# Two-layer transformer with three attention branches and routed mixture of experts

A Trainium2 kernel in raw Bass, and a series of changes to it. Each change is traced through the code, then its result is given.

The kernel normalises 512 tokens and runs a two-trip layer loop: three attention branches, a gated sum, a second norm, a router, 32 experts and a closing norm. The tensor engine fills eight PSUM banks, the scalar and vector engines read them, and GpSimd does small arithmetic and issues the row DMAs. Each token row is scattered into fixed 80-row expert blocks of `x_rows`; 16 pair turns process two experts each and store to `y_rows`, and `overflow` handles extra blocks in a runtime loop. Ordering is explicit: each `Signal` counts ticks per scope ("pre", "layer", "pair", "tail", "post", "over"), and `value` turns a scope, a layer and a turn into a semaphore target. A key with no tick yields a target of 0.

## The inputs

The reference program's inputs, by name, type and shape:

~~~text
x: float32 [1, 512, 1024]
positions: int32 [1, 512]
ln_in_g: float32 [1024]
ln_in_b: float32 [1024]
w_in: float32 [2, 1024, 8012]
b_forget: float32 [2, 8]
diff_lam: float32 [2, 4, 64]
diff_norm_g: float32 [2, 128]
w_br: float32 [2, 3, 512, 1024]
w_o: float32 [2, 1024, 1024]
ln1_g: float32 [2, 1024]
ln1_b: float32 [2, 1024]
w_router: float32 [1024, 32]
b_router: float32 [32]
w_gate: float32 [2, 32, 1024, 512]
w_up: float32 [2, 32, 1024, 512]
w_down: float32 [2, 32, 512, 1024]
ln2_g: float32 [2, 1024]
ln2_b: float32 [2, 1024]
~~~

## The kernel

This version passes the check below. Parts that the changes do not touch are left out, as marked.

~~~python
import math
from contextlib import ExitStack
import numpy as np
import concourse.bass as bass
from concourse import mybir
ALU = mybir.AluOpType
ACT = mybir.ActivationFunctionType
AX = mybir.AxisListType
F32 = mybir.dt.float32
BF16 = mybir.dt.bfloat16
I32 = mybir.dt.int32
U32 = mybir.dt.uint32
P = 128
T = 512
NT = T // P
D = 1024
KD = D // P
DEPTH = 2
HD = 64
CHUNK = 64
EPS = 1e-5
ALPHA = (2 * DEPTH) ** 0.25
SCALE = HD ** -0.5
NEG = -1e30
TAKEN = -3e38
TOPK = 128
NEXP = 32
NGRP = 4
EPG = NEXP // NGRP
DE = 512
FE = DE // P
BW = 512
KB = BW // P
IDX_H = 4
W_IN = 8012
COL = dict(dq=0, dk=512, dv=1024, sq=1536, sk=2048, sv=2560, iq=3072, ik=3328, iw=3392,
           fq=3396, fk=3908, fv=4420, ff=4932, g=4940)
BRANCHES = ("f", "d", "s")
WBR = dict(d=0, s=1, f=2)
PAIRS = 4
NSTEP = PAIRS * NT
CAP = 80
NOV = (2 * T - 1) // CAP
OVQ = (T - 1) // CAP
NBLK = NEXP + NOV
NPAIR = NEXP // 2
RING = 6
PIECE = 4096
MAGIC = 12582912.0
PI_LO = 3.1415925
C1, C2 = 6.28125, 0.0019350051879882812
C3 = 2 * math.pi - C1 - C2
class Signal:
# ... lines 54 to 59 left out
    def tick(self, key=None, by=1):
        s = self.book.scope
        self.n[s] += by
        if key is not None:
            self.marks[key] = (s, self.n[s])
        return by
    def value(self, s, n, l, i):
        c = self.total
        layer = c["layer"] + self.turns * c["pair"] + c["tail"]
        if s == "pre":
            return n
        if s == "over":
            return i * c["over"] + (c["pre"] + n)
        if s == "layer":
            return l * layer + (c["pre"] + n)
        if s == "pair":
            return l * layer + i * c["pair"] + (c["pre"] + c["layer"] + n)
        if s == "tail":
            return l * layer + (c["pre"] + c["layer"] + self.turns * c["pair"] + n)
        return c["pre"] + DEPTH * layer + n
    def at(self, key, l=0, i=NPAIR - 1):
        s, n = self.marks.get(key, ("pre", 0))
        return self.value(s, n, l, i)
    def start(self, l=0, i=0):
        return self.value(self.book.scope if self.book.scope == "pair" else "layer", 0, l, i)
    def now(self, l=0, i=NPAIR - 1):
        return self.value(self.book.scope, self.n[self.book.scope], l, i)
class Book:
    def __init__(self):
        self.totals, self.marks, self.live, self.where, self.scope = {}, {}, {}, {}, "pre"
# ... lines 90 to 93 left out
class Bank:
    def __init__(self, book, b, tensor, full, read):
        self.t = tensor
        self.full = Signal(book, f"bank{b}", full)
        self.read = read
def trunk(nc, book, ins, out):
# ... lines 100 to 102 left out
    C = CAP
    x_rows = nc.dram_tensor("x_rows", [NBLK * C, D], F32).ap()
    y_rows = nc.dram_tensor("y_rows", [NBLK * C, D], F32).ap()
    with ExitStack() as ctx:
        def sb(name, shape, dt=F32):
            return ctx.enter_context(nc.sbuf_tensor(name, shape, dt))
        def signal(name, turns=NPAIR):
            return Signal(book, name, ctx.enter_context(nc.semaphore(name)), turns)
        ps = ctx.enter_context(nc.psum_tensor("ps", [P, 8, 512], F32))
        bank = [Bank(book, b, ps[:, b, :], ctx.enter_context(nc.semaphore(f"bank{b}_full")),
                     ctx.enter_context(nc.semaphore(f"bank{b}_read"))) for b in range(8)]
# ... lines 114 to 119 left out
        iota_e = cf[:, 4 * P:4 * P + NEXP]
        iota_g = cf[:, 4 * P + NEXP:4 * P + 2 * NEXP]
        c0 = 4 * P + 2 * NEXP
        inv_freq, sign_half, m_half = cf[:, c0:c0 + 1], cf[:, c0 + 1:c0 + 2], cf[:, c0 + 2:c0 + 3]
        pick = cf[0:8, c0 + 3:c0 + 11]
        identb, chunk_mask, causal_mask = (cb[:, i * P:(i + 1) * P] for i in range(3))
        zeros = sb("zeros", [P, NEXP])
        wr = sb("wr", [P, KD, NEXP])
        br = sb("br", [P, NEXP])
        w_ff = sb("w_ff", [P, KD, 8])
        b_f = sb("b_f", [8, 1])
        lamv = sb("lamv", [P, 4, HD])
        lamw = sb("lamw", [P, 8])
# ... lines 133 to 150 left out
        gate = [scr[:, 12288:12800], scr[:, 12800:13312]]
        prod = scr[:, 13312:13824]
        ptb = scr[:, 14336:16384].rearrange("p (n w) -> p n w", n=2)
        relu = [scr[:, 14336:14848], scr[:, 14848:15360]]
        ffx, ffe = scr[0:8, 15360:15872], scr[0:8, 15872:16384]
        score = {1: scr[:, 10240:10496], 2: scr[:, 10496:10880], 3: scr[:, 10880:11392]}
        zero_row = scr[:, 11264:12288]
        cT = scr[0:8, 9728:10240]
        keep = scr[:, 16384:17152].bitcast(BF16)
        cos, sin = scr[:, 17152:17664], scr[:, 17664:18176]
        onorm = [sb("onorm0", [P, P])[:, :], sb("onorm1", [P, P])[:, :]]
        ln_g, ln_b = scr[:, 4096:5120], scr[:, 5120:6144]
        xin = [scr[0:C, 0:1024], scr[0:C, 1024:2048]]
# ... lines 164 to 168 left out
        RT = 14336
# ... lines 170 to 200 left out
        rms_t = [small[:, 18:19], small[:, 19:20]]
        top8 = small[:, 24:32]
        lameps = small[:, 32:36]
        neg_lam = lamw[:, 0:1]
        gscale = lamw[:, 1:2]
        const_land = signal("const_land")
        idle = ctx.enter_context(nc.semaphore("idle"))
        x_land = signal("x_land")
        pos_land = signal("pos_land")
        zero_land = signal("zero_land")
        small_land = signal("small_land")
        ln_land = signal("ln_land")
        out_land = signal("out_land")
# ... lines 214 to 233 left out
        aff_ready = signal("aff_ready")
        hot_ready = signal("hot_ready")
        slot_ready = signal("slot_ready")
        scattered = signal("scattered")
        xin_land = [signal(f"xin_land{n}") for n in range(2)]
        y_stored = [signal(f"y_stored{n}") for n in range(2)]
        ysb_free = [signal(f"ysb_free{n}") for n in range(2)]
        got_land = [signal(f"got_land{n}") for n in range(2)]
        got_used = signal("got_used")
        sched_ready = signal("sched_ready")
        over_w = signal("over_w")
        over_x = signal("over_x")
        over_t = signal("over_t")
# ... lines 247 to 258 left out
        def cols(slot, k0=KD):
            return ring[:, slot, :].rearrange("p (k c) -> p k c", k=k0)
# ... lines 261 to 265 left out
        def width(t):
            return (t + 1) * P
        def tok(t):
            return slice(t * P, (t + 1) * P)
        with nc.Block() as block:
            def over_load(sp, one, j, b):
                sp.wait_ge(over_y.sem, over_y.value("over", 0, 0, b))
                alone(sp)
                e = sp.value_load(sched[0:1, bass.ds(j + 1, 1)], min_val=0, max_val=NEXP - 1)
                for s, w in enumerate((w_gate, w_up, w_down)):
                    src = w[one, bass.ds(e, 1)].rearrange("o q (k p) c -> p (o q k) c", p=P)
                    sp.dma_start(cols(s, FE if s == 2 else KD), src).then_inc(over_w.sem, over_w.tick(by=16))
                sp.wait_ge(over_y.sem, over_y.value("over", 1, 0, b))
                alone(sp)
            def alone(eng):
                eng.sem_inc(idle, 1)
            blocks_before = {}
            def count_blocks(eng):
                blocks_before[eng.engine] = eng.alloc_register("blocks_before_" + eng.engine.name)
                eng.reg_mov(blocks_before[eng.engine], 0)
            def overflow(eng, l, body):
                eng.wait_ge(sched_ready.sem, sched_ready.at("sched", l))
                alone(eng)
                n_over = eng.value_load(sched[0:1, 0:1], min_val=0, max_val=NOV)
                before = eng.snap(blocks_before[eng.engine], min_val=0, max_val=NOV * DEPTH)
                with eng.Fori(0, NOV) as j:
                    with eng.If(j < n_over):
                        book.scope = "over"
                        body(j, before + j)
                book.scope = "tail"
                eng.reg_add(blocks_before[eng.engine], blocks_before[eng.engine], n_over)
            @block.sync
            def _(sp):
                book.scope = "pre"
                for src, dst in ((c_f32, cf[:, :]), (c_bf16, cb[:, :]),
# ... lines 301 to 303 left out
                                 (ln_in_b.partition_broadcast(P), ln_b)):
                    sp.dma_start(dst, src).then_inc(const_land.sem, const_land.tick("all", 16))
                sp.dma_start(h[:, :, :], x[0].rearrange("(t p) d -> p t d", p=P)).then_inc(
                    x_land.sem, x_land.tick("all", 16))
# ... lines 308 to 363 left out
            def _(pe):
# ... lines 365 to 369 left out
                def filled(ins, b, key):
                    book.where[key] = b
                    ins.then_inc(bank[b].full.sem, bank[b].full.tick(key))
                def in_sbuf(b, key, l=0, i=NPAIR - 1):
                    pe.wait_ge(bank[b].read, bank[b].full.at(key, l, i))
                def transpose_h(key, l=0):
                    for t in range(NT):
                        pe.wait_ge(h_ready.sem, h_ready.at((key, t), l))
                        for half in range(2):
                            b = 2 * (t % 2) + half
                            free(b, l)
                            for k in range(4):
                                kd = 4 * half + k
                                ins = nc.tensor.transpose(bank[b].t[:, k * P:(k + 1) * P],
                                                          h[:, t, kd * P:(kd + 1) * P], ident)
                            filled(ins, b, (key, t, half))
# ... lines 386 to 454 left out
                def attention(br, l):
# ... lines 456 to 466 left out
                    def scores(n):
                        p, t = divmod(n, NT)
                        W = width(t)
# ... lines 470 to 566 left out
                def route(l):
                    transposed("ln1", l)
                    free(4, l)
                    for t in range(NT):
                        for k in range(KD):
                            ins = mm(bank[4].t[:, t * NEXP:(t + 1) * NEXP], hT[:, k, tok(t)], wr[:, k, :],
                                     start=(k == 0), stop=(k == KD - 1))
                    filled(ins, 4, "router")
                    pe.wait_ge(hot_ready.sem, hot_ready.at("hot", l))
                    free(5, l)
                    for t in range(NT + 1):
                        for u in range(min(t + 1, NT)):
                            ins = mm(bank[5].t[:, t * NEXP:(t + 1) * NEXP], tri if u == t else ones, both[:, u, :],
                                     start=(u == 0), stop=(u == min(t, NT - 1)))
                    filled(ins, 5, "rank")
# ... lines 582 to 602 left out
                    def rows(n):
                        pe.wait_ge(xin_land[n].sem, xin_land[n].start(l, i))
                        free(0, l, i)
                        free(1, l, i)
                        turn_rows(n, 0, lambda ins, half: filled(ins, half, ("x", n, half)))
# ... lines 608 to 628 left out
                def over_block(l, j, b):
                    pe.wait_ge(over_x.sem, over_x.value("over", 16, 0, b))
                    for half in range(2):
                        for k in range(4):
# ... lines 633 to 635 left out
                    ins.then_inc(over_t.sem, over_t.tick())
                    pe.wait_ge(over_w.sem, over_w.value("over", 48, 0, b))
                    pe.wait_ge(over_xT.sem, over_xT.value("over", 1, 0, b))
                    up(0, 0, 2, lambda ins: None)
                    up(0, 1, 3, lambda ins: ins.then_inc(over_gu.sem, over_gu.tick()))
                    pe.wait_ge(over_h.sem, over_h.value("over", 1, 0, b))
                    down(0, 2, 0, 6)
                    down(0, 2, 1, 7).then_inc(over_y.sem, over_y.tick())
                    pe.wait_ge(over_ye.sem, over_ye.value("over", 1, 0, b))
                book.scope = "pre"
                pe.wait_ge(const_land.sem, const_land.at("all"))
                transpose_h("ln0")
                for b in range(4, 8):
                    pe.sem_inc(bank[b].full.sem, bank[b].full.tick())
                    pe.sem_inc(bank[b].read, 1)
                pe.sem_inc(over_y.sem, over_y.tick())
                count_blocks(pe)
                with pe.Fori(0, DEPTH) as l:
                    book.scope = "layer"
                    for b in range(4):
                        pe.wait_ge(bank[b].read, bank[b].full.now(l))
                    index_logits(l)
                    forget_logits(l)
# ... lines 659 to 670 left out
                    for b in range(8):
                        pe.wait_ge(bank[b].read, bank[b].full.now(l))
                    overflow(pe, l, lambda j, b: over_block(l, j, b))
                    transpose_h("ln2", l)
            @block.scalar
            def _(act):
                rope_n = [0]
                def filled(b, key, l=0, i=NPAIR - 1):
                    act.wait_ge(bank[b].full.sem, bank[b].full.at(key, l, i))
                def in_sbuf(b, key, l=0, i=NPAIR - 1):
                    act.wait_ge(bank[b].read, bank[b].full.at(key, l, i))
                def copy(dst, b, src, scale=1.0):
                    nc.scalar.activation(dst, src, ACT.Copy, scale=scale).then_inc(bank[b].read, 1)
# ... lines 684 to 717 left out
                def attention(br, l):
                    for n in range(NSTEP + 4):
                        if n < NSTEP:
                            W = width(n % NT)
# ... lines 722 to 764 left out
                with act.Fori(0, DEPTH) as l:
# ... lines 766 to 781 left out
                    nc.scalar.activation(lamw[:, 4:6], lamw[:, 2:4], ACT.Exp).then_inc(lam_exp.sem, lam_exp.tick("lam"))
                    act.wait_ge(ffe_ready.sem, ffe_ready.at("ffe", l))
                    nc.scalar.activation(ffe, ffe, ACT.Exp).then_inc(act_seq.sem, act_seq.tick())
                    act.wait_ge(act_seq.sem, act_seq.now(l))
                    nc.scalar.activation(ffe, ffe, ACT.Ln, bias=1.0).then_inc(ffl_ready.sem, ffl_ready.tick("ffl"))
                    for br_ in BRANCHES:
# ... lines 788 to 792 left out
                    nc.scalar.activation(aff, bank[4].t[:, 0:P].rearrange("p (t e) -> p t e", e=NEXP),
                                         ACT.Sigmoid).then_inc(bank[4].read, 1)
                    with act.Fori(0, NPAIR) as i:
                        book.scope = "pair"
                        def rows(n):
                            filled(0, ("x", n, 0), l, i)
                            copy(xT[n][:, 0:4, :], 0, bank[0].t[:, 0:4 * C].rearrange("p (k c) -> p k c", c=C))
                        def silu(n):
                            b = 2 + 2 * n
                            filled(b, ("gu", n, 0), l, i)
                            nc.scalar.activation(act_g[n], bank[b].t[:, 0:FE * C].rearrange("p (k c) -> p k c", c=C),
                                                 ACT.Silu).then_inc(bank[b].read, 1)
                        def y_half(n):
                            filled(6, ("y", n, 0), l, i)
                            act.wait_ge(ysb_free[n].sem, ysb_free[n].start(l, i))
                            copy(ysb[n][:, 0:512], 6, bank[6].t[0:C, :])
                        rows(0)
                        silu(0)
                        rows(1)
                        y_half(0)
                        silu(1)
                        y_half(1)
                    book.scope = "tail"
                    def over_silu(j, b):
                        act.wait_ge(over_gu.sem, over_gu.value("over", 1, 0, b))
                        nc.scalar.activation(act_g[0], bank[2].t[:, 0:FE * C].rearrange("p (k c) -> p k c", c=C),
                                             ACT.Silu).then_inc(over_act.sem, over_act.tick())
# ... lines 820 to 822 left out
            def _(dve):
                V = nc.vector
                def link(ins, l=0, i=NPAIR - 1, key=None):
                    ins.then_inc(dve_seq.sem, dve_seq.tick(key))
                    dve.wait_ge(dve_seq.sem, dve_seq.now(l, i))
                def filled(b, key, l=0, i=NPAIR - 1):
                    dve.wait_ge(bank[b].full.sem, bank[b].full.at(key, l, i))
                def in_sbuf(b, key, l=0, i=NPAIR - 1):
                    dve.wait_ge(bank[b].read, bank[b].full.at(key, l, i))
                def layer_norm(key, l, source):
                    for t in range(NT):
                        source(t)
                        for half in range(2):
                            ins = V.bn_stats(stats[:, t, half, :], h[:, t, half * 512:(half + 1) * 512])
                            ins.then_inc(dve_seq.sem, dve_seq.tick())
                        dve.wait_ge(dve_seq.sem, dve_seq.now(l))
                        alone(dve)
                        V.bn_aggr(moments[:, t, :], stats[:, t, :, :]).then_inc(
                            moments_ready.sem, moments_ready.tick((key, t)))
                    if key != "ln0":
                        dve.wait_ge(ln_land.sem, ln_land.at(key, l))
                    for t in range(NT):
                        dve.wait_ge(rstd_ready.sem, rstd_ready.at((key, t), l))
                        link(V.tensor_scalar(h[:, t, :], h[:, t, :], moments[:, t, 0:1], rstd[:, t:t + 1],
                                             ALU.subtract, ALU.mult), l)
                        link(V.tensor_tensor(h[:, t, :], h[:, t, :], ln_g, ALU.mult), l)
                        V.tensor_tensor(h[:, t, :], h[:, t, :], ln_b, ALU.add).then_inc(
                            h_ready.sem, h_ready.tick((key, t)))
                def rope(r, key, src_key, dst, l):
                    zb = book.where.get(src_key, 0)
                    in_sbuf(zb, src_key, l)
                    V.tensor_tensor(r1, z[r % 2], cos, ALU.mult).then_inc(dve_seq.sem, dve_seq.tick())
                    b = 4 + r % 2
                    filled(b, ("rope", r), l)
                    V.tensor_tensor(r2, bank[b].t, sin, ALU.mult).then_inc(bank[b].read, 1)
                    dve.wait_ge(dve_seq.sem, dve_seq.now(l))
                    in_sbuf(b, ("rope", r), l)
                    V.tensor_tensor(dst, r1, r2, ALU.add).then_inc(roped.sem, roped.tick(("n", r)))
                    roped.marks[key] = roped.marks[("n", r)]
                    dve.wait_ge(roped.sem, roped.now(l))
                def index_scores(l):
                    m = 0
                    for t in range(1, NT):
                        W = width(t)
                        for hd in range(IDX_H):
                            in_sbuf(hd, ("logit", t, hd), l)
                            w1 = iw[:, t, hd:hd + 1]
                            if hd == 0:
                                ins = V.tensor_scalar(score[t], relu[m % 2][:, 0:W], w1, None, ALU.mult)
                            else:
                                ins = V.scalar_tensor_tensor(score[t], relu[m % 2][:, 0:W], w1, score[t], ALU.mult,
                                                             ALU.add)
                            link(ins, l, key=("weighed", m))
                            m += 1
                        link(V.tensor_tensor(score[t][:, t * P:W], score[t][:, t * P:W], chunk_mask, ALU.add), l)
                def forget_sums(l):
                    b = book.where.get("ff", 0)
                    filled(b, "ff", l)
                    dve.wait_ge(small_land.sem, small_land.at("all", l))
                    V.tensor_scalar(ffx, bank[b].t[0:8, :], b_f[:, 0:1], None, ALU.add).then_inc(bank[b].read, 1)
                    in_sbuf(b, "ff", l)
                    V.scalar_tensor_tensor(ffe, ffx, -1.0, ffx, ALU.mult, ALU.min).then_inc(
                        ffe_ready.sem, ffe_ready.tick("ffe"))
                    dve.wait_ge(ffl_ready.sem, ffl_ready.at("ffl", l))
                    link(V.scalar_tensor_tensor(ffx, ffx, 0.0, ffe, ALU.min, ALU.subtract), l)
                    V.tensor_tensor_scan(cT[:, :], zeros[0:8, 0:1].to_broadcast([8, T]), ffx, 0.0, ALU.add, ALU.add).then_inc(
                        cum_ready.sem, cum_ready.tick("cum"))
                def pick_keys(l):
                    for t in range(1, NT):
                        for _ in range(TOPK // 8):
                            alone(dve)
                            link(V.max(top8, score[t]), l)
                            alone(dve)
                            link(V.match_replace(score[t], top8, score[t], TAKEN), l)
                        V.tensor_scalar(keep[:, (t - 1) * T:(t - 1) * T + width(t)], score[t], 0.5 * TAKEN, NEG,
                                        ALU.is_gt, ALU.mult).then_inc(keep_ready.sem, keep_ready.tick("keep"))
                def lambdas(l):
                    dve.wait_ge(lam_exp.sem, lam_exp.at("lam", l))
                    link(V.tensor_tensor(lamw[:, 6:7], lamw[:, 5:6], lamw[:, 4:5], ALU.subtract), l)
                    V.tensor_tensor(neg_lam, lamw[:, 6:7], laminit[:, 0:1], ALU.subtract).then_inc(
                        dve_seq.sem, dve_seq.tick())
                    link(V.tensor_scalar(norm_g[:, :], norm_g[:, :], laminit[:, 1:2], None, ALU.mult), l)
                def attention(br, l):
                    def row_max(n):
                        W = width(n % NT)
# ... lines 908 to 912 left out
                    def normalise(n):
                        W = width(n % NT)
# ... lines 915 to 929 left out
                    def take_probs(n):
                        W = width(n % NT)
                        filled(5, ("pt", br, n, 1), l)
                        if n >= 2:
                            filled(6 + n % 2, ("o", br, n - 2), l)
                        V.tensor_copy(ptb[:, n % 2, 512:512 + W], bank[5].t[:, 0:W]).then_inc(bank[5].read, 1)
                    def head_norm(n):
                        b = 6 + n % 2
                        dve.wait_ge(rms_ready.sem, rms_ready.at(n, l))
                        filled(b, ("o", br, n), l)
                        V.scalar_tensor_tensor(onorm[n % 2], bank[b].t[:, 0:P], rms[n % 2], norm_g[:, :], ALU.mult,
                                               ALU.mult).then_inc(bank[b].read, 1)
                    for n in range(NSTEP + 3):
                        if n < NSTEP:
                            row_max(n)
                        if 1 <= n < NSTEP + 1:
                            normalise(n - 1)
# ... lines 947 to 950 left out
                def gated_sum(br, l):
                    for c in range(KD):
                        b = c % 2
                        in_sbuf(b, ("g", br, c), l)
                        filled(2 + b, ("br", br, c), l)
                        dst = yT[:, c, :] if br == BRANCHES[0] else prod
                        V.tensor_tensor(dst, gate[b], bank[2 + b].t, ALU.mult).then_inc(bank[2 + b].read, 1)
                        in_sbuf(2 + b, ("br", br, c), l)
                        if br != BRANCHES[0]:
                            V.tensor_tensor(yT[:, c, :], yT[:, c, :], prod, ALU.add).then_inc(
                                y_ready.sem, y_ready.tick("y"))
                            dve.wait_ge(y_ready.sem, y_ready.now(l))
                def mixer_rows(l):
                    def source(t):
                        for half in range(2):
                            b = 4 + (2 * t + half) % 4
                            filled(b, ("m", t, half), l)
                            hh = h[:, t, half * 512:(half + 1) * 512]
                            V.scalar_tensor_tensor(hh, hh, ALPHA, bank[b].t, ALU.mult, ALU.add).then_inc(
                                bank[b].read, 1)
                            in_sbuf(b, ("m", t, half), l)
                    return source
                def route(l):
                    L = lambda ins: link(ins, l)
                    in_sbuf(4, "router", l)
                    L(V.memset(gsc[:, :, :], NEG))
                    for t in range(NT):
                        L(V.tensor_tensor(sel[:, t, :], aff[:, t, :], br[:, :], ALU.add))
                    for g in range(NT * NGRP):
                        alone(dve)
                        L(V.max(srt[:, g, :], sel.rearrange("p t e -> p (t e)")[:, g * EPG:(g + 1) * EPG]))
                    L(V.tensor_tensor(gsc[:, :, 0:NGRP], srt[:, :, 0].rearrange("p (t g) -> p t g", g=NGRP),
                                      srt[:, :, 1].rearrange("p (t g) -> p t g", g=NGRP), ALU.add))
                    for t in range(NT):
                        alone(dve)
                        L(V.max(gtop[:, t, :], gsc[:, t, :]))
                        alone(dve)
                        L(V.max_index(gidx[:, t, :], gtop[:, t, :], gsc[:, t, :]))
                    L(V.tensor_copy(gidf, gidx[:, :, 0]))
                    for t in range(NT):
                        L(V.tensor_scalar(gm[:, t, :], iota_g, gidf[:, t:t + 1], None, ALU.is_equal))
                    L(V.tensor_scalar(tmp, gm, -NEG, NEG, ALU.mult, ALU.add))
                    L(V.tensor_tensor(sel, sel, gm, ALU.mult))
                    L(V.tensor_tensor(sel, sel, tmp, ALU.add))
                    for t in range(NT):
                        alone(dve)
                        L(V.max(etop[:, t, :], sel[:, t, :]))
                        alone(dve)
                        L(V.max_index(eidx[:, t, :], etop[:, t, :], sel[:, t, :]))
                    for k in range(2):
                        L(V.tensor_copy(eidf[:, k, :], eidx[:, :, k]))
                        for t in range(NT):
                            L(V.tensor_scalar(hot[:, k, t, :], iota_e, eidf[:, k, t:t + 1], None, ALU.is_equal))
                    V.tensor_tensor(both, hot[:, 0], hot[:, 1], ALU.add).then_inc(hot_ready.sem, hot_ready.tick("hot"))
# ... lines 1005 to 1012 left out
                    for k in range(2):
                        L(V.tensor_tensor(tmp, hot[:, k], bank[5].t[:, 0:P].rearrange("p (t e) -> p t e", e=NEXP),
                                          ALU.mult))
                        L(V.tensor_reduce(rank[:, k, :], tmp, AX.X, ALU.add))
                    V.tensor_copy(cum, bank[5].t[:, P:P + NEXP]).then_inc(bank[5].read, 1)
                    in_sbuf(5, "rank", l)
                    L(V.tensor_scalar(ovc, cum, float(C), None, ALU.is_gt))
# ... lines 1020 to 1068 left out
                V.tensor_scalar(z[0], z[0], -PI_LO, PI_LO, ALU.max, ALU.min).then_inc(
                    angle_ready.sem, angle_ready.tick("angles"))
                dve.wait_ge(x_land.sem, x_land.at("all"))
                layer_norm("ln0", 0, lambda t: None)
                dve.wait_ge(act_seq.sem, act_seq.at("trig"))
                link(V.tensor_scalar(sin, sin, sign_half, None, ALU.mult), key="trig")
                dve.wait_ge(pool_seq.sem, pool_seq.at("zeros"))
                count_blocks(dve)
                with dve.Fori(0, DEPTH) as l:
                    book.scope = "layer"
                    dve.wait_ge(small_land.sem, small_land.at("all", l))
                    pairs = lamv[:, :, :].rearrange("p (a b) d -> p a b d", b=2)
                    link(V.tensor_tensor(pairs[:, :, 0, :], pairs[:, :, 0, :], pairs[:, :, 1, :], ALU.mult), l)
                    V.tensor_reduce(lamw[:, 2:4], pairs[:, :, 0, :], AX.X, ALU.add).then_inc(
                        lam_prod.sem, lam_prod.tick("lam"))
                    b_iw = book.where.get("iw", 0)
                    filled(b_iw, "iw", l)
                    V.tensor_scalar(iw[:, :, :], bank[b_iw].t[:, 0:NT * IDX_H].rearrange("p (t c) -> p t c", c=IDX_H),
                                    (IDX_H * HD) ** -0.5, None, ALU.mult).then_inc(bank[b_iw].read, 1)
                    in_sbuf(b_iw, "iw", l)
                    for r, (key, dst) in enumerate((("iq0", iqT[:, 0, :]), ("iq1", iqT[:, 1, :]), ("ik", ikT))):
                        rope(r, key, key, dst, l)
                    dve.wait_ge(zero_land.sem, zero_land.at("all"))
                    index_scores(l)
                    forget_sums(l)
                    lambdas(l)
                    pick_keys(l)
                    r = 3
                    for br_ in BRANCHES:
                        if br_ != "f":
                            for what, dst in (("q", qT), ("k", kT)):
                                for n in range(KB):
                                    rope(r, (br_ + what, n), (br_ + what, n), dst[:, n, :], l)
                                    r += 1
                        attention(br_, l)
                        gated_sum(br_, l)
                    layer_norm("ln1", l, mixer_rows(l))
                    route(l)
                    with dve.Fori(0, NPAIR) as i:
                        book.scope = "pair"
                        def rows(n):
                            filled(1, ("x", n, 1), l, i)
                            V.tensor_copy(xT[n][:, 4:8, :], bank[1].t[:, 0:4 * C].rearrange(
                                "p (k c) -> p k c", c=C)).then_inc(bank[1].read, 1)
                        def hidden(n):
                            b = 3 + 2 * n
                            in_sbuf(b - 1, ("gu", n, 0), l, i)
                            filled(b, ("gu", n, 1), l, i)
                            V.tensor_tensor(hid[n], act_g[n], bank[b].t[:, 0:FE * C].rearrange(
                                "p (k c) -> p k c", c=C), ALU.mult).then_inc(bank[b].read, 1)
                        def y_half(n):
                            filled(7, ("y", n, 1), l, i)
                            dve.wait_ge(ysb_free[n].sem, ysb_free[n].start(l, i))
                            V.tensor_copy(ysb[n][:, 512:1024], bank[7].t[0:C, :]).then_inc(bank[7].read, 1)
                        rows(0)
                        hidden(0)
                        rows(1)
                        y_half(0)
                        hidden(1)
                        y_half(1)
                    book.scope = "tail"
                    for n in range(2):
                        dve.wait_ge(y_stored[n].sem, y_stored[n].at("y", l))
                    def over_block(j, b):
                        dve.wait_ge(over_t.sem, over_t.value("over", 1, 0, b))
                        for half in range(2):
                            ins = V.tensor_copy(xT[0][:, 4 * half:4 * half + 4, :],
                                                bank[half].t[:, 0:4 * C].rearrange("p (k c) -> p k c", c=C))
                        ins.then_inc(over_xT.sem, over_xT.tick())
                        dve.wait_ge(over_act.sem, over_act.value("over", 1, 0, b))
                        V.tensor_tensor(hid[0], act_g[0], bank[3].t[:, 0:FE * C].rearrange("p (k c) -> p k c", c=C),
                                        ALU.mult).then_inc(over_h.sem, over_h.tick())
                        dve.wait_ge(over_y.sem, over_y.value("over", 1, 0, b))
                        V.tensor_copy(ysb[0][:, 0:512], bank[6].t[0:C, :])
                        V.tensor_copy(ysb[0][:, 512:1024], bank[7].t[0:C, :]).then_inc(over_ye.sem, over_ye.tick())
                    overflow(dve, l, over_block)
                    layer_norm("ln2", l, combine(l))
            @block.gpsimd
            def _(pool):
                G = nc.gpsimd
                def inverse_roots(key, l=0):
                    for t in range(NT):
                        pool.wait_ge(moments_ready.sem, moments_ready.at((key, t), l))
                        alone(pool)
                        G.tensor_scalar(lameps[:, t:t + 1], moments[:, t, 1:2], EPS, None, ALU.add).then_inc(
                            pool_seq.sem, pool_seq.tick())
                        pool.wait_ge(pool_seq.sem, pool_seq.now(l))
                        alone(pool)
                        G.tensor_tensor(rstd[:, t:t + 1], lameps[:, t:t + 1], m_half, ALU.pow).then_inc(
                            rstd_ready.sem, rstd_ready.tick((key, t)))
                def norm_params(key, g, b, l):
                    for src, dst in ((g, ln_g), (b, ln_b)):
                        pool.dma_start(dst, src[bass.ds(l, 1), :].rearrange("o c -> (o c)").partition_broadcast(P)
                                       ).then_inc(ln_land.sem, ln_land.tick(key, 16))
                def load_rows(l, n, blk, i=NPAIR - 1):
                    pool.dma_start(xin[n], x_rows[blk, :]).then_inc(xin_land[n].sem, xin_land[n].tick("x", 16))
                book.scope = "pre"
                for sig in ysb_free:
                    pool.sem_inc(sig.sem, sig.tick())
                G.memset(zeros[:, :], 0.0).then_inc(pool_seq.sem, pool_seq.tick("zeros"))
                pool.wait_ge(pool_seq.sem, pool_seq.now())
                alone(pool)
                pool.wait_ge(const_land.sem, const_land.at("all"))
                alone(pool)
                inverse_roots("ln0")
                G.memset(zero_row, 0.0).then_inc(pool_seq.sem, pool_seq.tick())
                pool.wait_ge(pool_seq.sem, pool_seq.now())
                for dst in (x_rows, y_rows[NEXP * C:, :]):
                    n, rest = divmod(dst.shape[0], P)
                    pool.dma_start(dst[0:n * P, :].rearrange("(n p) d -> p n d", p=P),
                                   zero_row.unsqueeze(1).to_broadcast([P, n, D])).then_inc(
                        zero_land.sem, zero_land.tick("all", 16))
                    if rest:
                        pool.dma_start(dst[n * P:, :], zero_row[0:rest, :]).then_inc(
                            zero_land.sem, zero_land.tick("all", 16))
                count_blocks(pool)
                with pool.Fori(0, DEPTH) as l:
                    book.scope = "layer"
                    for n in range(NSTEP):
                        pool.wait_ge(ssq_ready.sem, ssq_ready.at(n, l))
                        alone(pool)
                        G.tensor_scalar(rms_t[n % 2], ssq[n % 2], 1.0 / P, EPS, ALU.mult, ALU.add).then_inc(
                            pool_seq.sem, pool_seq.tick())
                        pool.wait_ge(pool_seq.sem, pool_seq.now(l))
                        alone(pool)
                        G.tensor_tensor(rms[n % 2], rms_t[n % 2], m_half, ALU.pow).then_inc(
                            rms_ready.sem, rms_ready.tick(n))
                    for n in (NSTEP - 2, NSTEP - 1):
                        b = 6 + n % 2
                        pool.wait_ge(bank[b].full.sem, bank[b].full.at(("o", "s", n), l))
                        alone(pool)
                    norm_params("ln1", ln1_g, ln1_b, l)
                    inverse_roots("ln1", l)
                    pool.wait_ge(h_ready.sem, h_ready.at(("ln1", NT - 1), l))
                    alone(pool)
                    norm_params("ln2", ln2_g, ln2_b, l)
                    pool.wait_ge(zero_land.sem, zero_land.at("all"))
                    alone(pool)
                    pool.wait_ge(slot_ready.sem, slot_ready.at("slot", l))
                    alone(pool)
                    for k in range(2):
                        for t in range(NT):
                            pool.indirect_dma_start(
                                out=x_rows, out_offset=bass.IndirectOffsetOnAxis(ap=slot_keep[:, k, t:t + 1], axis=0),
                                in_=h[:, t, :], in_offset=None).then_inc(scattered.sem, scattered.tick("all", 16))
                    pool.wait_ge(scattered.sem, scattered.at("all", l))
                    alone(pool)
                    load_rows(l, 0, slice(0, C))
                    load_rows(l, 1, slice(C, 2 * C))
                    with pool.Fori(0, NPAIR) as i:
                        book.scope = "pair"
                        for n in range(2):
                            for half in range(2):
                                b = 6 + half
                                pool.wait_ge(bank[b].read, bank[b].full.at(("y", n, half), l, i))
                                alone(pool)
                            pool.dma_start(y_rows[bass.ds((i * 2 + n) * C, C), :], ysb[n]).then_inc(
                                y_stored[n].sem, y_stored[n].tick("y", 16))
                            pool.wait_ge(bank[1].full.sem, bank[1].full.at(("x", n, 1), l, i))
                            alone(pool)
                            load_rows(l, n, bass.ds((i * 2 + n + 2) * C, C), i)
                        for n in range(2):
                            pool.wait_ge(y_stored[n].sem, y_stored[n].now(l, i))
                            pool.sem_inc(ysb_free[n].sem, ysb_free[n].tick())
                    book.scope = "tail"
                    for n in range(2):
                        pool.wait_ge(xin_land[n].sem, xin_land[n].now(l))
                        alone(pool)
                    def over_rows(j, b):
                        pool.dma_start(xin[0], x_rows[bass.ds(j * C + NEXP * C, C), :]).then_inc(
                            over_x.sem, over_x.tick(by=16))
                        pool.wait_ge(over_ye.sem, over_ye.value("over", 1, 0, b))
                        alone(pool)
                        pool.dma_start(y_rows[bass.ds(j * C + NEXP * C, C), :], ysb[0]).then_inc(
                            over_st.sem, over_st.tick(by=16))
                        pool.wait_ge(over_st.sem, over_st.value("over", 16, 0, b))
                        alone(pool)
                    overflow(pool, l, over_rows)
                    for n in range(2):
                        pool.wait_ge(y_stored[n].sem, y_stored[n].now(l))
                        alone(pool)
                    for t in range(NT):
# ... lines 1251 to 1266 left out
_INS = ['x', 'positions', 'ln_in_g', 'ln_in_b', 'w_in', 'b_forget', 'diff_lam', 'diff_norm_g', 'w_br', 'w_o', 'ln1_g',
        'ln1_b', 'w_router', 'b_router', 'w_gate', 'w_up', 'w_down', 'ln2_g', 'ln2_b']
def constants():
# ... lines 1270 to 1273 left out
    e = np.tile(np.arange(NEXP, dtype=np.float32), (P, 1))
# ... lines 1275 to 1286 left out
def kernel(**inputs):
# ... lines 1288 to 1292 left out
    while True:
        nc = bacc.Bacc("TRN2", target_bir_lowering=False, num_devices=1)
        args = [nc.dram_tensor(k, a.shape, mybir.dt.from_np(a.dtype), kind="ExternalInput").ap()
                for k, a in arrays.items()]
        out = nc.dram_tensor("out", (1, T, D), F32, kind="ExternalOutput").ap()
# ... lines 1298 to 1303 left out
~~~

## The check

Each version is built for the chip and then run in the instruction-level simulator with its race detector on. The run must end, and the outputs must be finite and agree with the reference within bounds. A version can fail by a data race (a PSUM bank conflict among them), a semaphore race, a deadlock, NaN or inf, wrong values, a read of memory that it has not written, or a refusal by the build. The simulator fills memory that was never written with NaN and refuses most reads of bytes that still belong to an earlier tile.

## Change 1, to the kernel above

~~~diff
--- before.py
+++ after.py
@@ -69,7 +69,7 @@
         if s == "pre":
             return n
         if s == "over":
-            return i * c["over"] + (c["pre"] + n)
+            return i * c["over"] + n
         if s == "layer":
             return l * layer + (c["pre"] + n)
         if s == "pair":
@@ -123,7 +123,7 @@
         inv_freq, sign_half, m_half = cf[:, c0:c0 + 1], cf[:, c0 + 1:c0 + 2], cf[:, c0 + 2:c0 + 3]
         pick = cf[0:8, c0 + 3:c0 + 11]
         identb, chunk_mask, causal_mask = (cb[:, i * P:(i + 1) * P] for i in range(3))
-        zeros = sb("zeros", [P, NEXP])
+        zeros = sb("zeros", [P, 256])
         wr = sb("wr", [P, KD, NEXP])
         br = sb("br", [P, NEXP])
         w_ff = sb("w_ff", [P, KD, 8])
@@ -154,7 +154,6 @@
         relu = [scr[:, 14336:14848], scr[:, 14848:15360]]
         ffx, ffe = scr[0:8, 15360:15872], scr[0:8, 15872:16384]
         score = {1: scr[:, 10240:10496], 2: scr[:, 10496:10880], 3: scr[:, 10880:11392]}
-        zero_row = scr[:, 11264:12288]
         cT = scr[0:8, 9728:10240]
         keep = scr[:, 16384:17152].bitcast(BF16)
         cos, sin = scr[:, 17152:17664], scr[:, 17664:18176]
@@ -237,7 +236,6 @@
         scattered = signal("scattered")
         xin_land = [signal(f"xin_land{n}") for n in range(2)]
         y_stored = [signal(f"y_stored{n}") for n in range(2)]
-        ysb_free = [signal(f"ysb_free{n}") for n in range(2)]
         got_land = [signal(f"got_land{n}") for n in range(2)]
         got_used = signal("got_used")
         sched_ready = signal("sched_ready")
@@ -645,10 +643,6 @@
                 book.scope = "pre"
                 pe.wait_ge(const_land.sem, const_land.at("all"))
                 transpose_h("ln0")
-                for b in range(4, 8):
-                    pe.sem_inc(bank[b].full.sem, bank[b].full.tick())
-                    pe.sem_inc(bank[b].read, 1)
-                pe.sem_inc(over_y.sem, over_y.tick())
                 count_blocks(pe)
                 with pe.Fori(0, DEPTH) as l:
                     book.scope = "layer"
@@ -804,7 +798,7 @@
                                                  ACT.Silu).then_inc(bank[b].read, 1)
                         def y_half(n):
                             filled(6, ("y", n, 0), l, i)
-                            act.wait_ge(ysb_free[n].sem, ysb_free[n].start(l, i))
+                            act.wait_ge(y_stored[n].sem, y_stored[n].start(l, i))
                             copy(ysb[n][:, 0:512], 6, bank[6].t[0:C, :])
                         rows(0)
                         silu(0)
@@ -1088,7 +1082,6 @@
                     in_sbuf(b_iw, "iw", l)
                     for r, (key, dst) in enumerate((("iq0", iqT[:, 0, :]), ("iq1", iqT[:, 1, :]), ("ik", ikT))):
                         rope(r, key, key, dst, l)
-                    dve.wait_ge(zero_land.sem, zero_land.at("all"))
                     index_scores(l)
                     forget_sums(l)
                     lambdas(l)
@@ -1118,7 +1111,7 @@
                                 "p (k c) -> p k c", c=C), ALU.mult).then_inc(bank[b].read, 1)
                         def y_half(n):
                             filled(7, ("y", n, 1), l, i)
-                            dve.wait_ge(ysb_free[n].sem, ysb_free[n].start(l, i))
+                            dve.wait_ge(y_stored[n].sem, y_stored[n].start(l, i))
                             V.tensor_copy(ysb[n][:, 512:1024], bank[7].t[0:C, :]).then_inc(bank[7].read, 1)
                         rows(0)
                         hidden(0)
@@ -1139,6 +1132,7 @@
                         V.tensor_tensor(hid[0], act_g[0], bank[3].t[:, 0:FE * C].rearrange("p (k c) -> p k c", c=C),
                                         ALU.mult).then_inc(over_h.sem, over_h.tick())
                         dve.wait_ge(over_y.sem, over_y.value("over", 1, 0, b))
+                        dve.wait_ge(over_st.sem, over_st.value("over", 0, 0, b))
                         V.tensor_copy(ysb[0][:, 0:512], bank[6].t[0:C, :])
                         V.tensor_copy(ysb[0][:, 512:1024], bank[7].t[0:C, :]).then_inc(over_ye.sem, over_ye.tick())
                     overflow(dve, l, over_block)
@@ -1163,24 +1157,17 @@
                 def load_rows(l, n, blk, i=NPAIR - 1):
                     pool.dma_start(xin[n], x_rows[blk, :]).then_inc(xin_land[n].sem, xin_land[n].tick("x", 16))
                 book.scope = "pre"
-                for sig in ysb_free:
-                    pool.sem_inc(sig.sem, sig.tick())
                 G.memset(zeros[:, :], 0.0).then_inc(pool_seq.sem, pool_seq.tick("zeros"))
                 pool.wait_ge(pool_seq.sem, pool_seq.now())
                 alone(pool)
                 pool.wait_ge(const_land.sem, const_land.at("all"))
                 alone(pool)
                 inverse_roots("ln0")
-                G.memset(zero_row, 0.0).then_inc(pool_seq.sem, pool_seq.tick())
-                pool.wait_ge(pool_seq.sem, pool_seq.now())
                 for dst in (x_rows, y_rows[NEXP * C:, :]):
-                    n, rest = divmod(dst.shape[0], P)
-                    pool.dma_start(dst[0:n * P, :].rearrange("(n p) d -> p n d", p=P),
-                                   zero_row.unsqueeze(1).to_broadcast([P, n, D])).then_inc(
+                    n = dst.shape[0] * D // P // 256
+                    pool.dma_start(dst.rearrange("r d -> (r d)").rearrange("(p n c) -> p n c", p=P, c=256),
+                                   zeros[:, :].unsqueeze(1).to_broadcast([P, n, 256])).then_inc(
                         zero_land.sem, zero_land.tick("all", 16))
-                    if rest:
-                        pool.dma_start(dst[n * P:, :], zero_row[0:rest, :]).then_inc(
-                            zero_land.sem, zero_land.tick("all", 16))
                 count_blocks(pool)
                 with pool.Fori(0, DEPTH) as l:
                     book.scope = "layer"
@@ -1227,9 +1214,6 @@
                             pool.wait_ge(bank[1].full.sem, bank[1].full.at(("x", n, 1), l, i))
                             alone(pool)
                             load_rows(l, n, bass.ds((i * 2 + n + 2) * C, C), i)
-                        for n in range(2):
-                            pool.wait_ge(y_stored[n].sem, y_stored[n].now(l, i))
-                            pool.sem_inc(ysb_free[n].sem, ysb_free[n].tick())
                     book.scope = "tail"
                     for n in range(2):
                         pool.wait_ge(xin_land[n].sem, xin_land[n].now(l))
~~~

The change zeroes `x_rows` and the overflow rows of `y_rows` from a widened `zeros`, replaces `ysb_free` with waits on `y_stored`, and drops the "pre" increments together with the "pre" term of the "over" case in `value`. Two things are to be checked: whether `y_stored[n].start(l, i)` covers every earlier store that reads `ysb[n]`, and whether every signal waited on at "over" values has no ticks outside that scope.

`y_stored[n]` gets 16 from the store of `ysb[n]` in each pair turn. With `NPAIR` = 16 a layer adds 256, so `y_stored[n].start(l, i)` is 256*l + 16*i, the full count of all earlier pair stores. Pool issues turn i's store only after banks 6 and 7 are read, so after both `y_half` copies, and a later store cannot fill the count. Overflow stores of `ysb[0]` tick `over_st`; Pool waits for each to land before it issues the next layer's `load_rows`, which feed that layer's first `ysb` values. Within overflow, the new wait is 16*b.

The `over_*` signals tick in overflow bodies. `over_y` alone had a "pre" tick, and that line is deleted, so b * `c["over"]` + n counts exactly: `over_load` first waits for b, the number of earlier blocks.

The zeroing DMAs now read `zeros`, a separate buffer that keeps its memset value, so `index_scores` writes none of their bytes. The sizes divide evenly: 3520 rows give n = 110, 960 rows give 30. Banks 4 to 7 each lose one "pre" tick of `full` and one `read` increment; the targets of both come from `full`, so they fall by the same 1.

Verdict: it passes the check.

Result: the version passed the check.

## Change 2, to the kernel above

~~~diff
--- before.py
+++ after.py
@@ -645,10 +645,6 @@
                 book.scope = "pre"
                 pe.wait_ge(const_land.sem, const_land.at("all"))
                 transpose_h("ln0")
-                for b in range(4, 8):
-                    pe.sem_inc(bank[b].full.sem, bank[b].full.tick())
-                    pe.sem_inc(bank[b].read, 1)
-                pe.sem_inc(over_y.sem, over_y.tick())
                 count_blocks(pe)
                 with pe.Fori(0, DEPTH) as l:
                     book.scope = "layer"
~~~

The change removes the increments that the tensor engine makes before the layer loop on `full` and `read` of banks 4 to 7 and on `over_y`. Two things are to be checked: whether every wait target on `full` and `read` of those banks falls by the same count, and whether the `over_y` waits in `over_load` and `over_block` still match the increments that remain.

The deleted lines gave one `full` and one `read` increment to each of banks 4 to 7. `full.tick()` recorded the first under "pre", so `c["pre"]` of those banks goes from 1 to 0. `read` has no counter of its own: its targets come from `full`, as in `pe.wait_ge(bank[b].read, bank[b].full.now(l))`. `value` adds `c["pre"]` in every scope but "pre", so the targets on both semaphores fall by 1, and so do both counts. No data stood behind the lost increments, because `transpose_h("ln0")` fills only banks 0 to 3.

`over_y` keeps one tick per overflow block, on `down(0, 2, 1, 7)`. The first wait in `over_load` falls from b + 1 to b, the number of earlier blocks. The second wait there and the one in the vector engine's `over_block` fall from b + 2 to b + 1, which block b's own tick completes. For block 0 the first target is 0; the increment that used to meet it was issued before the layer loop, so it ordered nothing that a layer does.

Verdict: it passes the check.

Result: the version passed the check.

## Change 3, to the kernel above

~~~diff
--- before.py
+++ after.py
@@ -937,6 +937,8 @@
                         b = 6 + n % 2
                         dve.wait_ge(rms_ready.sem, rms_ready.at(n, l))
                         filled(b, ("o", br, n), l)
+                        if n >= 2:
+                            filled(b, ("on", n - 2), l)
                         V.scalar_tensor_tensor(onorm[n % 2], bank[b].t[:, 0:P], rms[n % 2], norm_g[:, :], ALU.mult,
                                                ALU.mult).then_inc(bank[b].read, 1)
                     for n in range(NSTEP + 3):
@@ -1088,7 +1090,6 @@
                     in_sbuf(b_iw, "iw", l)
                     for r, (key, dst) in enumerate((("iq0", iqT[:, 0, :]), ("iq1", iqT[:, 1, :]), ("ik", ikT))):
                         rope(r, key, key, dst, l)
-                    dve.wait_ge(zero_land.sem, zero_land.at("all"))
                     index_scores(l)
                     forget_sums(l)
                     lambdas(l)
~~~

The change adds a wait on `("on", n - 2)` before `head_norm` writes `onorm[n % 2]`, and removes the vector engine's wait on `zero_land` before `index_scores`. Two things are to be checked: whether the key `("on", n - 2)` names a tick on `bank[b].full` already issued without waiting on this write, and whether the DMAs reading `zero_row` have finished before `index_scores` writes `score[3]`.

`head_norm` runs inside `attention`, and the added `filled(b, ("on", n - 2), l)` only waits; for a key with no tick on that bank, `at` returns the target 0. In each layer the vector engine calls `index_scores(l)` before its first `attention`, so the second place is met first.

Before its layer loop, Pool zeroes 3520 rows (27*128 + 64) and 960 rows (7*128 + 64) with four DMAs, each adding 16 to `zero_land`. All four read `zero_row`, which is `scr[:, 11264:12288]`. At t = 3, hd = 0, `index_scores` writes `score[3]`, `scr[:, 10880:11392]`. The two share columns 11264 to 11391.

The deleted line was the vector engine's wait for those DMAs. Its wait on `pool_seq.at("zeros")` marks the memset of `zeros`, issued before the DMAs, and `rstd_ready` for "ln0" is ticked before them too. Pool's own `zero_land` wait comes after "ln1", too late for this write. In layer 0 the write to `scr` can therefore land while a DMA still reads `zero_row`, and scores go out in place of zeros.

Verdict: it fails with a data race.

Result: the version failed with a data race.

~~~text
RaceCondition: Single-core race (core 0)
WRITE(scr) without proper synchronization with prior op READ(scr) that updates zero_land to 16, but this WRITE only waited on zero_land >= 0. The prior op is SDMA packets on SWDGE queue 0 (qPoolDynamic) engines 0,1,2,3,4,5,6,7,8,9,10,11,12,13,14,15 (#0 on engine 0).
Prior Instruction I-8166 :  PL DMACopy wait:S[pool_seq]>=6 out=[dt.float32@x_rows_set:[[1024, 128], [131072, 27], [1, 1024]]] in=[dt.float32@scr_set+11264:[[18176, 128], [0, 27], [1, 1024]]] queue=qPoolDynamic mode=Copy oob_is_err=True cce_op=AluOpType.bypass single_packet=False ant_dge_precooked=False  update:S[zero_land]+=16
[cut]
~~~

## Change 4, to the kernel above

~~~diff
--- before.py
+++ after.py
@@ -1088,8 +1088,12 @@
                     in_sbuf(b_iw, "iw", l)
                     for r, (key, dst) in enumerate((("iq0", iqT[:, 0, :]), ("iq1", iqT[:, 1, :]), ("ik", ikT))):
                         rope(r, key, key, dst, l)
-                    dve.wait_ge(zero_land.sem, zero_land.at("all"))
                     index_scores(l)
+                    dve.wait_ge(small_land.sem, small_land.at("all", l))
+                    pairs = lamv[:, :, :].rearrange("p (a b) d -> p a b d", b=2)
+                    link(V.tensor_tensor(pairs[:, :, 0, :], pairs[:, :, 0, :], pairs[:, :, 1, :], ALU.mult), l)
+                    V.tensor_reduce(lamw[:, 2:4], pairs[:, :, 0, :], AX.X, ALU.add).then_inc(
+                        lam_prod.sem, lam_prod.tick("lam"))
                     forget_sums(l)
                     lambdas(l)
                     pick_keys(l)
@@ -1104,12 +1108,13 @@
                         gated_sum(br_, l)
                     layer_norm("ln1", l, mixer_rows(l))
                     route(l)
+                    def rows(n, i=0):
+                        filled(1, (book.scope, "x", n, 1), l, i)
+                        V.tensor_copy(xT[n][:, 4:8, :], bank[1].t[:, 0:4 * C].rearrange(
+                            "p (k c) -> p k c", c=C)).then_inc(bank[1].read, 1)
+                    rows(0)
                     with dve.Fori(0, NPAIR) as i:
                         book.scope = "pair"
-                        def rows(n):
-                            filled(1, ("x", n, 1), l, i)
-                            V.tensor_copy(xT[n][:, 4:8, :], bank[1].t[:, 0:4 * C].rearrange(
-                                "p (k c) -> p k c", c=C)).then_inc(bank[1].read, 1)
                         def hidden(n):
                             b = 3 + 2 * n
                             in_sbuf(b - 1, ("gu", n, 0), l, i)
@@ -1120,11 +1125,11 @@
                             filled(7, ("y", n, 1), l, i)
                             dve.wait_ge(ysb_free[n].sem, ysb_free[n].start(l, i))
                             V.tensor_copy(ysb[n][:, 512:1024], bank[7].t[0:C, :]).then_inc(bank[7].read, 1)
-                        rows(0)
                         hidden(0)
-                        rows(1)
+                        rows(1, i)
                         y_half(0)
                         hidden(1)
+                        rows(0, i)
                         y_half(1)
                     book.scope = "tail"
                     for n in range(2):
~~~

The change drops the `zero_land` wait before `index_scores`, adds a `lamv` product and reduction after it, and moves `rows(0)` ahead of the pair loop and to each turn's end under scoped keys. Two things are to be checked: whether `lamw[:, 2:4]` holds the sum of a single product of the `lamv` pairs, and whether each `filled` in `rows` waits for the matching fill of bank 1.

At the top of the layer body the vector engine already puts the product of the `lamv` pairs into `pairs[:, :, 0, :]`. The added block multiplies that result by `pairs[:, :, 1, :]` again, so `lamw[:, 2:4]` receives the sum of a*b*b. This is one fault.

The tensor engine fills bank 1 under `("x", n, half)`. `rows` now looks up `(book.scope, "x", n, 1)`, which no fill carries, so `at` returns 0 and the copy waits for no fill. From `rows`, bank 1 also gets 33 `read` increments per layer for the 32 fills of the pair turns. This is a second fault.

Both stand after `index_scores(l)`, which is met first. For t = 3 it writes `score[3]`, `scr[:, 10880:11392]`. Pool's four zeroing DMAs, each adding 16 to `zero_land`, read `zero_row`, `scr[:, 11264:12288]`; 128 columns are shared. The deleted wait was the vector engine's order after them: `pool_seq.at("zeros")` marks an earlier memset, and Pool waits on `zero_land` only after "ln1". In layer 0 the write races with a DMA's read.

Verdict: it fails with a data race.

Result: the version failed with a data race.

~~~text
RaceCondition: Single-core race (core 0)
WRITE(scr) without proper synchronization with prior op READ(scr) that updates zero_land to 16, but this WRITE only waited on zero_land >= 0. The prior op is SDMA packets on SWDGE queue 0 (qPoolDynamic) engines 0,1,2,3,4,5,6,7,8,9,10,11,12,13,14,15 (#0 on engine 0).
Prior Instruction I-8144 :  PL DMACopy wait:S[pool_seq]>=6 out=[dt.float32@x_rows_set:[[1024, 128], [131072, 27], [1, 1024]]] in=[dt.float32@scr_set+11264:[[18176, 128], [0, 27], [1, 1024]]] queue=qPoolDynamic mode=Copy oob_is_err=True cce_op=AluOpType.bypass single_packet=False ant_dge_precooked=False  update:S[zero_land]+=16
[cut]
~~~

## Change 5, to the kernel above

~~~diff
--- before.py
+++ after.py
@@ -1163,8 +1163,6 @@
                 def load_rows(l, n, blk, i=NPAIR - 1):
                     pool.dma_start(xin[n], x_rows[blk, :]).then_inc(xin_land[n].sem, xin_land[n].tick("x", 16))
                 book.scope = "pre"
-                for sig in ysb_free:
-                    pool.sem_inc(sig.sem, sig.tick())
                 G.memset(zeros[:, :], 0.0).then_inc(pool_seq.sem, pool_seq.tick("zeros"))
                 pool.wait_ge(pool_seq.sem, pool_seq.now())
                 alone(pool)
~~~

The change removes the increment that the GpSimd engine gives each `ysb_free` semaphore before the layer loop. Two things are to be checked: whether the targets from `ysb_free[n].start(l, i)` fall by the same count in both `y_half` functions, and whether the first write of `ysb[n]` in each layer is ordered after every earlier access of those bytes.

Pool ticks `ysb_free[n]` once per pair turn, behind `pool.wait_ge(y_stored[n].sem, y_stored[n].now(l, i))`; the deleted loop added one tick in "pre". Both `y_half` functions run with `book.scope` equal to "pair", so `start(l, i)` is 16*l + i + `c["pre"]`. The term goes from 1 to 0 and one increment goes with it, so on the scalar and vector engines alike each target above 0 is reached by the same Pool tick that reached it before.

In layer 0, turn 0, the target is 0. The deleted increments were the first thing in Pool's stream, ahead of the memset of `zeros`, so waiting for them ordered no access to `ysb[n]`; the copies still stand behind the fills of banks 6 and 7. In layer 1, turn 0, the target is 16, ticked once `y_stored[n]` holds 256, all of layer 0's pair stores. The overflow store of `ysb[0]` is covered separately: Pool waits on `over_st` before it issues layer 1's `load_rows`, whose rows the tensor engine awaits on `xin_land`.

Verdict: it passes the check.

Result: the version passed the check.
